# A change to a kernel

A Trainium2 kernel in Tile. Each change is traced through the code before it is run; then its result is given, and at the end why.

## The inputs

From the reference program:

~~~python
D_MODEL = 2048
BATCH = 1
SEQ = 256
DEPTH = 2
N_MEM = 256
GRID_W = 64
HEAD_DIM = 128
MIX_WIDTH = D_MODEL
MEM_HEADS = 4
MEM_WIDTH = MEM_HEADS * HEAD_DIM
TOK_WIDTH = MIX_WIDTH - MEM_WIDTH
CHUNK = 128
A_GROUPS = TOK_WIDTH // HEAD_DIM
A_GROUP_DIM = HEAD_DIM
Q_HEADS = TOK_WIDTH // HEAD_DIM
KV_HEADS = 4
Q_PER_KV = Q_HEADS // KV_HEADS
KV_WIDTH = KV_HEADS * HEAD_DIM
Q_BLOCK = 128
ROPE_THETA = 10000.0
ROPE_PAIRS = HEAD_DIM // 4
D_FF = ((8 * D_MODEL // 3 + 255) // 256) * 256
N_MIXERS = 2
N_A = (DEPTH + 1) // 2
N_B = DEPTH // 2
EPS = 1e-6
kernel_name = "hybrid_gmlp_axial_gqa_memory_encoder"
_drawn_inputs = setup_inputs
def setup_inputs(seed: int = 0) -> dict:
    key = jax.random.key(seed)
    ks = jax.random.split(key, 20)
    f32 = jnp.float32
    def nrm(k, shape, fan_in):
        return jax.random.normal(k, shape, f32) * (fan_in ** -0.5)
    def gain(k, shape):
        return 1.0 + 0.02 * jax.random.normal(k, shape, f32)
    return {
        "x": jax.random.normal(ks[0], (BATCH, SEQ, D_MODEL), f32),
        "mem": jax.random.normal(ks[1], (BATCH, N_MEM, D_MODEL), f32),
        "g_mix": gain(ks[2], (DEPTH, D_MODEL)),
        "g_ffn": gain(ks[3], (DEPTH, D_MODEL)),
        "w_in_a": nrm(ks[4], (N_A, D_MODEL, 2 * TOK_WIDTH + MEM_WIDTH), D_MODEL),
        "g_v_a": gain(ks[5], (N_A, TOK_WIDTH)),
        "w_spatial": nrm(ks[6], (N_A, A_GROUPS, CHUNK, CHUNK), CHUNK),
        "b_spatial": 0.02 * jax.random.normal(ks[7], (N_A, A_GROUPS, CHUNK), f32),
        "w_in_b": nrm(ks[8], (N_B, D_MODEL, TOK_WIDTH + 2 * KV_WIDTH + MEM_WIDTH), D_MODEL),
        "g_q_b": gain(ks[9], (N_B, HEAD_DIM)),
        "g_k_b": gain(ks[10], (N_B, HEAD_DIM)),
        "g_mem": gain(ks[11], (DEPTH, D_MODEL)),
        "w_mem_kv": nrm(ks[12], (DEPTH, D_MODEL, 2 * MEM_WIDTH), D_MODEL),
        "g_mq": gain(ks[13], (DEPTH, HEAD_DIM)),
        "g_mk": gain(ks[14], (DEPTH, HEAD_DIM)),
        "w_out": nrm(ks[15], (DEPTH, MIX_WIDTH, D_MODEL), MIX_WIDTH),
        "w_gate_up": nrm(ks[16], (DEPTH, D_MODEL, 2 * D_FF), D_MODEL),
        "w_down": nrm(ks[17], (DEPTH, D_FF, D_MODEL), D_FF),
    }
def setup_inputs(seed=0):
    import zlib
    import numpy as np
    out = dict(_drawn_inputs(seed))
    spreads = {}
    factors = {'g_mix': 3.162,
     'g_ffn': 3.025,
     'g_v_a': 4.681,
     'b_spatial': 4.845,
     'g_q_b': 8.0,
     'g_k_b': 8.0,
     'g_mem': 8.0,
     'g_mq': 8.0,
     'g_mk': 8.0}
    for name, (base, spread) in spreads.items():
        noise = np.random.default_rng([zlib.crc32(name.encode()), seed]).standard_normal(out[name].shape)
        drawn = base * np.exp(spread * noise) if base else spread * noise
        out[name] = __import__('jax').numpy.asarray(drawn.astype(out[name].dtype))
    for name, factor in factors.items():
        out[name] = (out[name] * factor).astype(out[name].dtype)
    return out
~~~

## The kernel

This version passes the check below.

~~~python
from contextlib import ExitStack
import numpy as np
import concourse.bass as bass
import concourse.tile as tile
from concourse import mybir
from concourse.masks import make_identity
from concourse._compat import with_exitstack
F32 = mybir.dt.float32
F32R = mybir.dt.float32r
U16 = mybir.dt.uint16
AF = mybir.ActivationFunctionType
ALU = mybir.AluOpType
AX = mybir.AxisListType
P = 128
D = 2048
S = 256
DEPTH = 2
HD = 128
TOK = 1536
MEMW = 512
DFF = 5632
GRID_W = 64
ROPE_THETA = 10000.0
EPS = 1e-6
NB = 512
NT = S // P
KD = D // P
KC2 = 2
KC4 = 4
MIX_TILES = 36
FFN_TILES = 26
W_TILES = 3
RAW_TILES = 4
KC3 = 3
COLUMNS = ("mix", "ffn", "mem")
class Parts:
    def __init__(self):
        self.ap, self.whole = {}, {}
    def put(self, kc, t, hi, lo):
        self.ap[kc, t] = (hi, lo)
    def get(self, kc, t):
        return self.ap[kc, t]
@with_exitstack
def encoder(ctx: ExitStack, tc: tile.TileContext, x, x_t, mem, mem_t, columns, w_in_a, g_v_a, spatial_t, w_in_b,
            g_q_b, g_k_b, w_mem_kv, g_mq, g_mk, w_out, w_gate_up, w_down, rope_c, rope_s, out):
    nc = tc.nc
    PS = bass.MemoryType.PSUM
    const = ctx.enter_context(tc.tile_pool(name="const", bufs=1))
    xp = ctx.enter_context(tc.tile_pool(name="xp", bufs=1))
    hp = ctx.enter_context(tc.tile_pool(name="hp", bufs=16))
    wp = ctx.enter_context(tc.tile_pool(name="wp", bufs=W_TILES))
    kp = ctx.enter_context(tc.tile_pool(name="kp", bufs=2))
    sp = ctx.enter_context(tc.tile_pool(name="sp", bufs=4))
    psa = ctx.enter_context(tc.tile_pool(name="psa", bufs=4, space=PS))
    room = {}
    uid = [0]
    def nm(s):
        uid[0] += 1
        return f"{s}_{uid[0]}"
    def big(dt=F32, shape=None):
        return room["p"].tile(shape or [P, NB], dt, tag="a", name=nm("a"))
    def small(n, long=False):
        return sp.tile([P, n], F32, tag=f"{'r' if long else 's'}{n}", name=nm(f"s{n}"), bufs=8 if long else 6)
    def open_rooms(scope, name, tiles, banks):
        room["p"] = scope.enter_context(tc.tile_pool(name=name, bufs=tiles, reuse_waits="tile"))
        room["m"] = scope.enter_context(tc.tile_pool(name=f"ps_{name}", bufs=4 // banks, space=PS))
        room["banks"] = banks
    def banks2():
        return room["m"].tile([P, 2, NB], F32, tag="m", name=nm("m"))
    def misc():
        if room["banks"] == 2:
            return banks2()[:, 0]
        return room["m"].tile([P, NB], F32, tag="m", name=nm("m"))
    def v4(a):
        return a.rearrange("p (c n) -> p c n", n=P)
    def bcast4(col):
        return col.unsqueeze(2).to_broadcast([P, 4, P])
    junk = kp.tile([P, 2 * P], F32, name="junk", bufs=1)
    clock = [0]
    queue = []
    def later(delay, fn):
        queue.append((clock[0] + delay, len(queue), fn))
    def tick():
        clock[0] += 1
        run_due(clock[0])
    def run_due(until):
        while True:
            due = sorted(q for q in queue if q is not None and q[0] <= until)
            if not due:
                return
            queue[due[0][1]] = None
            due[0][2]()
    def flush():
        run_due(1 << 30)
    ident = const.tile([P, P], F32, name="ident")
    make_identity(nc, ident)
    mhalf = const.tile([P, 8], F32, name="mhalf")
    nc.gpsimd.memset(mhalf, -0.5)
    X2 = [[xp.tile([P, 2, NB], F32, name=f"x_{t}_{i}") for i in range(2)] for t in range(NT)]
    X = [[X2[t][j // 2][:, j % 2] for j in range(4)] for t in range(NT)]
    def load_x(t, j):
        nc.sync.dma_start(X[t][j], x[0, t * P:(t + 1) * P, j * NB:(j + 1) * NB])
    cols = const.tile([P, len(COLUMNS) * 32 + 12], F32, name="cols")
    bcol = cols[:, len(COLUMNS) * 32:]
    def gslice(kind, l):
        at = 32 * COLUMNS.index(kind) + 16 * l
        return cols[:, at:at + 16]
    ghead, rope_t = {}, {}
    def held(tile, behind):
        nc.gpsimd.tensor_scalar(tile, behind, 1.0, 0.0, ALU.mult, ALU.add)
    def load_tables(l, behind=None):
        names = [(f"mq{l}", g_mq[l], True), (f"mk{l}", g_mk[l], False)]
        if l:
            names += [("q", g_q_b[0], True), ("k", g_k_b[0], False)]
            r = big()
            for i, (key, src) in enumerate((("c", rope_c), ("s", rope_s))):
                rope_t[key] = v4(r)[:, NT * i:NT * i + NT]
                nc.gpsimd.dma_start(rope_t[key], src.rearrange("(t p) d -> p t d", p=P))
        t = big()
        for i, (key, src, query) in enumerate(names):
            ghead[key] = t[:, i * P:(i + 1) * P]
            if behind is not None:
                held(ghead[key][:, :1], behind)
            nc.gpsimd.dma_start(ghead[key], src.partition_broadcast(P))
            if query:
                nc.gpsimd.tensor_scalar(ghead[key], ghead[key], HD ** -0.5, 0.0, ALU.mult, ALU.add)
    def rsqrt_mean(ss, n, width, r=None):
        m = small(n)
        nc.gpsimd.tensor_scalar(m, ss, 1.0 / width, EPS, ALU.mult, ALU.add)
        if r is None:
            r = small(n, long=True)
        nc.gpsimd.tensor_tensor(r, m, mhalf[:, :n], ALU.pow)
        return r
    def split(src, shape):
        hi = big(F32R, shape)
        lo = big(F32R, shape)
        nc.scalar.copy(hi, src)
        nc.vector.tensor_tensor(lo, src, hi.bitcast(F32), ALU.subtract)
        return hi, lo
    def matmul3(out, a, b, start, stop):
        nc.tensor.matmul(out, lhsT=a[0], rhs=b[0], start=start, stop=False)
        nc.tensor.matmul(out, lhsT=a[1], rhs=b[0], start=False, stop=False)
        nc.tensor.matmul(out, lhsT=a[0], rhs=b[1], start=False, stop=stop)
    def transpose4(src, dst):
        for c in range(4):
            nc.tensor.transpose(dst[:, c * P:(c + 1) * P], src[:, c * P:(c + 1) * P], ident)
    def turned(src, ticks, then, over=False):
        a, b = big(F32, [P, 4, P]), big(F32, [P, 4, P])
        planes, back = [i.bitcast(U16).rearrange("p c n -> p (c n)") for i in (a, b)]
        nc.scalar.copy(planes.rearrange("p (h n) -> p h n", h=2), src.bitcast(U16).rearrange("p (n h) -> p h n", h=2))
        nc.scalar.dma_start_transpose(back.rearrange("p (c n) -> p c n", n=P), planes)
        def finish():
            words = src.rearrange("p (c n) -> p c n", c=4) if over else a
            halves = (src.bitcast(U16) if over else planes).rearrange("p (n h) -> p n h", h=2)
            nc.scalar.copy(halves, back.rearrange("p (h n) -> p n h", h=2))
            then(words)
        later(ticks, finish)
    def square_sum(src, out):
        for i in range(2):
            nc.scalar.activation(junk, src[:, 2 * P * i:2 * P * (i + 1)], AF.Square, accum_out=out[:, i:i + 1])
    def norm_piece(src, t, j, g, parts, keep):
        tp = misc()
        transpose4(src, tp)
        gained(tp, t, j, g, parts, keep)
        return tp
    def kept(dt, shape):
        return hp.tile(shape, dt, tag="h", name=nm("h"))
    def gained(tp, t, j, g, parts, keep):
        hi = keep(F32R, [P, 4, P])
        lo = keep(F32R, [P, 4, P])
        for c in range(4):
            gc = g[:, 4 * j + c:4 * j + c + 1]
            nc.scalar.activation(hi[:, c, :], v4(tp)[:, c, :], AF.Copy, scale=gc)
            nc.vector.scalar_tensor_tensor(lo[:, c, :], v4(tp)[:, c, :], gc, hi[:, c, :].bitcast(F32), ALU.mult,
                                           ALU.subtract)
            parts.put(4 * j + c, t, hi[:, c, :], lo[:, c, :])
        parts.whole[j, t] = hi, lo
    def gained_pair(src, i, g, parts, keep):
        hi = keep(F32R, [P, 2, S])
        lo = keep(F32R, [P, 2, S])
        for c in range(2):
            gc = g[:, 2 * i + c:2 * i + c + 1]
            nc.scalar.activation(hi[:, c], src[:, c], AF.Copy, scale=gc)
            nc.vector.scalar_tensor_tensor(lo[:, c], src[:, c], gc, hi[:, c].bitcast(F32), ALU.mult, ALU.subtract)
            for t in range(NT):
                ts = slice(t * P, (t + 1) * P)
                parts.put(2 * i + c, t, hi[:, c, ts], lo[:, c, ts])
    class Norm:
        def __init__(self):
            self.ss = [small(8, long=True) for _ in range(NT)]
        def add(self, src, t, j):
            square_sum(src, self.ss[t][:, 2 * j:2 * j + 2])
        def finish(self, out=(None, None)):
            self.r = []
            for t in range(NT):
                tot = small(1)
                nc.vector.tensor_reduce(tot, self.ss[t], AX.X, ALU.add)
                self.r.append(rsqrt_mean(tot, 1, D, out[t]))
    def halves(raw, n, step=KC4):
        hi = wp.tile([P, KC4, NB], F32R, tag="whi", name=nm("whi"))[:, :n]
        lo = wp.tile([P, KC4, NB], F32R, tag="wlo", name=nm("wlo"))[:, :n]
        for c in range(0, n, step):
            cut = slice(c, min(c + step, n))
            nc.scalar.copy(hi[:, cut], raw[:, cut])
            nc.vector.tensor_tensor(lo[:, cut], raw[:, cut], hi[:, cut].bitcast(F32), ALU.subtract)
        return [(hi[:, c, :], lo[:, c, :]) for c in range(n)]
    class Linear:
        def __init__(self, parts, w, n0, nk=KD):
            self.parts, self.w, self.n0, self.left, self.first, self.raw = parts, w, n0, nk, True, {}
            self.acc = [psa.tile([P, NB], F32, tag="acc", name=nm("acc")) for _ in range(NT)]
        def fetch(self, k0, n, cuts=None, engine=nc.sync):
            if k0 not in self.raw:
                self.raw[k0] = wp.tile([P, KC4, NB], F32, tag="raw", name=nm("raw"), bufs=RAW_TILES)
            for c, m in cuts or [(0, n)]:
                src = self.w[(k0 + c) * P:(k0 + c + m) * P, self.n0:self.n0 + NB]
                engine.dma_start(self.raw[k0][:, c:c + m], src.rearrange("(c p) n -> p c n", p=P))
        def run(self, units, step=KC2):
            for k0, n in units:
                if k0 not in self.raw:
                    self.fetch(k0, n)
                raw = self.raw.pop(k0)
                parts = halves(raw[:, :n], n, step)
                for s in range(0, n, KC2):
                    m = min(KC2, n - s)
                    self.left -= m
                    for t in range(NT):
                        for c in range(m):
                            matmul3(self.acc[t], self.parts.get(k0 + s + c, t), parts[s + c],
                                    self.first and c == 0, self.left == 0 and c == m - 1)
                    self.first = False
                    tick()
            return self.acc
    kd = [(k, KC4) for k in range(0, KD, KC4)]
    def linear(parts, w, n0, units=kd, nk=KD):
        return Linear(parts, w, n0, nk).run(units)
    def activation_sums(a0, a1, apart=False):
        if apart:
            q = room["p"].tile([P, KC3, NB], F32, tag="T", name=nm("T"), bufs=2)[:, 0].rearrange("p (c n) -> p c n", n=P)
        else:
            q = big(F32, [P, 4, P])
        nc.vector.tensor_tensor(q[:, 0], a1[:, 0], a1[:, 1], ALU.subtract)
        nc.vector.tensor_tensor(q[:, 2], a1[:, 0], a0[:, 0], ALU.subtract)
        nc.vector.tensor_tensor(q[:, 1], a0[:, 0], q[:, 0], ALU.subtract)
        nc.vector.tensor_tensor(q[:, 3], a0[:, 1], q[:, 1], ALU.subtract)
        if apart:
            hi, lo = [kp.tile([P, 4, P], F32R, tag="sg", name=nm("sg"), bufs=2) for _ in range(2)]
            nc.scalar.copy(hi, q)
            nc.vector.tensor_tensor(lo, q, hi.bitcast(F32), ALU.subtract)
        else:
            hi, lo = split(q, [P, 4, P])
        return [(hi[:, i, :], lo[:, i, :]) for i in range(4)]
    class Columns(list):
        def __init__(self, whole):
            self.whole = whole
            super().__init__(whole[:, n] for n in range(2))
    class Pair:
        def __init__(self, parts, sums, w, na, nb, order, fast, into=None, onto=None):
            self.parts, self.sums, self.w, self.na, self.nb = parts, sums, w, na, nb
            self.into, self.onto = into, onto
            self.bank, self.two, self.part, self.ready = {}, {}, {}, {}
            self.order, self.fast = order, fast
            some = [i for i in order if i in fast]
            many = len(order) - len(some)
            self.of = {1: len(some), 5: len(some), 6: len(some), 7: len(some), 8: 2 * many}
            self.most = len(some) + 2 * many
            self.inmost = some[-1] if some else None
            self.out = into
        def run(self, follow=None):
            for n, i in enumerate(self.order):
                self.prepare(i)
                if n + 1 < len(self.order):
                    self.prepare(self.order[n + 1])
                elif follow:
                    follow.prepare(follow.order[0])
                (self.seven if i in self.fast else self.eight)(i, *self.ready.pop(i))
                if i == self.inmost:
                    self.inner()
        def prepare(self, i):
            if i in self.ready:
                return
            raw = self.fetch(i)
            self.ready[i] = (raw,)
            if i in self.fast:
                T = room["p"].tile([P, KC3, NB], F32, tag="T", name=nm("T"), bufs=2)
                w01 = raw[:, 0].unsqueeze(1).to_broadcast([P, 2, NB])
                nc.vector.tensor_tensor(T[:, :2], raw[:, 1:4:2], w01, ALU.add)
                nc.vector.tensor_tensor(raw[:, 0], T[:, 0], raw[:, 3], ALU.add)
                nc.vector.tensor_tensor(T[:, 2], raw[:, 0], raw[:, 2], ALU.add)
                self.ready[i] = raw, T
        def fetch(self, i):
            raw = wp.tile([P, KC4, NB], F32, tag="raw", name=nm("raw"), bufs=RAW_TILES)
            rows = slice(2 * i * P, (2 * i + 2) * P)
            for cut, n0 in ((slice(1, 3), self.na), (slice(0, 4, 3), self.nb)):
                nc.sync.dma_start(raw[:, cut], self.w[rows, n0:n0 + NB].rearrange("(c p) n -> p c n", p=P))
            return raw
        def add(self, name, a, b):
            if name not in self.bank:
                if name in (1, 5, 6, 7):
                    both = (1, 6) if name in (1, 6) else (5, 7)
                    self.two[both] = banks2()
                    self.bank.update({one: self.two[both][:, i] for i, one in enumerate(both)})
                else:
                    self.bank[name] = psa.tile([P, NB], F32, tag="acc", name=nm("acc"))
            self.part.setdefault(name, 0)
            self.part[name] += 1
            matmul3(self.bank[name], a, b, self.part[name] == 1, self.part[name] == self.of.get(name, self.most))
        def seven(self, i, raw, T):
            t2, w00, w10, w11 = halves(raw, KC4)
            t1, t3, t4 = halves(T, KC3)
            get, (q5, s2, q7, q3) = self.parts.get, self.sums[i]
            k0, k1 = 2 * i, 2 * i + 1
            inner = [(1, get(k0, 0), w00), (6, s2, t2), (5, q5, t1), (7, q7, t3)]
            outer = [(2, get(k1, 0), w10), (3, q3, w11), (4, get(k1, 1), t4)]
            if self.bank:
                inner, outer = inner[:2] + outer[:2], inner[2:] + outer[2:]
            for some in (inner, outer):
                for name, a, b in some:
                    self.add(name, a, b)
                tick()
        def eight(self, i, raw):
            done = i == self.order[-1]
            w01, w00, w10, w11 = halves(raw, 4)
            get, k0, k1 = self.parts.get, 2 * i, 2 * i + 1
            for t, names in ((0, (2, 3)), (1, (4, 8))):
                for name, pair in zip(names, ((w00, w10), (w01, w11))):
                    self.add(name, get(k0, t), pair[0])
                    self.add(name, get(k1, t), pair[1])
                if done:
                    self.outer(t)
                tick()
        def inner(self):
            b = self.bank
            E = room["p"].tile([P, 4, NB], F32, tag="e", name=nm("e"), bufs=1)
            nc.scalar.copy(E[:, 0], b[1])
            nc.vector.tensor_tensor(E[:, 3], b[6], E[:, 0], ALU.subtract)
            nc.vector.tensor_tensor(E[:, 1:3], self.two[5, 7], E[:, 3:].to_broadcast([P, 2, NB]), ALU.add)
            nc.vector.tensor_tensor(E[:, 3], b[5], E[:, 2], ALU.add)
            if self.into:
                for t in range(NT):
                    later(1 + t, lambda t=t: self.add_inner(E, t))
            self.whole = E
            self.out = self.into or [[E[:, 2 * t + n] for n in range(2)] for t in range(NT)]
        def add_inner(self, E, t):
            o = self.into[t]
            if t:
                nc.vector.tensor_tensor(o[0], o[0], E[:, 2], ALU.subtract)
                nc.vector.tensor_tensor(o[1], o[1], E[:, 3], ALU.add)
            else:
                nc.vector.tensor_tensor(o.whole, o.whole, E[:, :2], ALU.add)
        def outer(self, t):
            o = self.out
            for n, name in enumerate(((2, 3), (4, 8))[t]):
                op = ALU.subtract if name == 4 and not self.into else ALU.add
                nc.vector.tensor_tensor(o[t][n], self.bank[name], o[t][n], op)
            if self.onto:
                nc.gpsimd.dma_start(self.onto[t], self.whole[:, 2 * t:2 * t + 2], accum_op=ALU.add)
    def head_norm(acc, r, gain, rope=False):
        ss = small(8)
        for t in range(NT):
            for h in range(4):
                hs = slice(h * P, (h + 1) * P)
                nc.scalar.activation(junk[:, :P], acc[t][:, hs], AF.Square, scale=r[t],
                                     accum_out=ss[:, 4 * t + h:4 * t + h + 1])
        rh = rsqrt_mean(ss, 8, HD)
        res = []
        for t in range(NT):
            rr = small(4)
            nc.vector.tensor_scalar(rr, rh[:, 4 * t:4 * t + 4], r[t], None, ALU.mult)
            qn = big()
            for h in range(4):
                hs = slice(h * P, (h + 1) * P)
                nc.vector.scalar_tensor_tensor(qn[:, hs], acc[t][:, hs], rr[:, h:h + 1], gain, ALU.mult, ALU.mult)
            if rope:
                q5 = qn.rearrange("p (n a h e) -> p n a h e", a=2, h=2, e=32)
                t1 = big()
                nc.vector.tensor_tensor(v4(t1), v4(qn), rope_t["c"][:, t, :].unsqueeze(1).to_broadcast([P, 4, P]), ALU.mult)
                t2 = big()
                t25 = t2.rearrange("p (n a h e) -> p n a h e", a=2, h=2, e=32)
                rs4 = rope_t["s"][:, t, :].rearrange("p (a h e) -> p a h e", h=2, e=32)
                for h in range(2):
                    nc.vector.tensor_tensor(t25[:, :, :, h, :], q5[:, :, :, 1 - h, :],
                                            rs4[:, :, h, :].unsqueeze(1).to_broadcast([P, 4, 2, 32]), ALU.mult)
                nc.vector.tensor_tensor(t1, t1, t2, ALU.add)
                qn = t1
            res.append(qn)
        return res
    def heads_T(qn):
        hi = [big(F32R, [P, 2, S]) for _ in range(2)]
        lo = [big(F32R, [P, 2, S]) for _ in range(2)]
        for t in range(NT):
            ts = slice(t * P, (t + 1) * P)
            tp = misc()
            transpose4(qn[t], tp)
            for pr in range(2):
                src = v4(tp)[:, 2 * pr:2 * pr + 2, :]
                nc.scalar.copy(hi[pr][:, :, ts], src)
                nc.vector.tensor_tensor(lo[pr][:, :, ts], src, hi[pr][:, :, ts].bitcast(F32), ALU.subtract)
        return hi, lo
    def attend(qn, waits, keys, values, kv_of, kc0, parts, dma=False):
        st = {}
        def head(p, h):
            return p[0][h // 2][:, h % 2, :], p[1][h // 2][:, h % 2, :]
        def queries():
            st["qT"] = heads_T(qn)
        def scores(pr):
            for h in (2 * pr, 2 * pr + 1):
                kp_ = head(keys(), kv_of(h))
                qp_ = head(st["qT"], h)
                sc = misc()
                for t in range(NT):
                    ts = slice(t * P, (t + 1) * P)
                    matmul3(sc[:, t * S:(t + 1) * S], (qp_[0][:, ts], qp_[1][:, ts]), kp_, True, True)
                nmx = small(2)
                nc.vector.tensor_reduce(nmx, sc.rearrange("p (t k) -> p t k", t=NT), AX.X, ALU.max, negate=True)
                pe = big()
                sm = small(2)
                for t in range(NT):
                    nc.scalar.activation(pe[:, t * S:(t + 1) * S], sc[:, t * S:(t + 1) * S], AF.Exp,
                                         bias=nmx[:, t:t + 1], accum_out=sm[:, t:t + 1])
                rcp = small(2)
                nc.vector.reciprocal(rcp, sm)
                for t in range(NT):
                    nc.vector.tensor_scalar(pe[:, t * S:(t + 1) * S], pe[:, t * S:(t + 1) * S], rcp[:, t:t + 1], None,
                                            ALU.mult)
                st["p", h] = pe
        def turn(pr):
            for h in (2 * pr, 2 * pr + 1):
                pn = st["p", h]
                if dma:
                    def halves_of(whole, h=h):
                        hi, lo = split(whole.rearrange("p (t k) n -> p k t n", t=NT), [P, 2, NT, P])
                        st["t", h] = [a.rearrange("p k t n -> p (k t n)") for a in (hi, lo)]
                    turned(pn, 3, halves_of, True)
                    continue
                pt = misc()
                for t in range(NT):
                    for kc in range(2):
                        nc.tensor.transpose(pt[:, kc * S + t * P:kc * S + (t + 1) * P],
                                            pn[:, t * S + kc * P:t * S + (kc + 1) * P], ident)
                st["t", h] = split(pt, [P, NB])
        def weigh(pr):
            V = values()
            po = misc()
            for hh in range(2):
                h = 2 * pr + hh
                kv = kv_of(h)
                phi, plo = st["t", h]
                for kc in range(2):
                    vhi, vlo = V[kc]
                    vs, ks = slice(kv * P, (kv + 1) * P), slice(kc * S, (kc + 1) * S)
                    matmul3(po[:, hh * S:(hh + 1) * S], (vhi[:, vs], vlo[:, vs]), (phi[:, ks], plo[:, ks]),
                            kc == 0, kc == 1)
            hi, lo = split(po.rearrange("p (h s) -> p h s", h=2), [P, 2, S])
            for hh in range(2):
                for t in range(NT):
                    ts = slice(t * P, (t + 1) * P)
                    parts.put(kc0 + 2 * pr + hh, t, hi[:, hh, ts], lo[:, hh, ts])
        later(waits[0], queries)
        for wait, f in zip(waits[1:], (scores, turn, weigh)):
            for pr in range(2):
                later(wait + pr, lambda f=f, pr=pr: f(pr))
    def scaled(acc, r):
        res = []
        for t in range(NT):
            hi = big(F32R)
            lo = big(F32R)
            nc.scalar.activation(hi, acc[t], AF.Copy, scale=r[t])
            nc.vector.scalar_tensor_tensor(lo, acc[t], r[t], hi.bitcast(F32), ALU.mult, ALU.subtract)
            res.append((hi, lo))
        return res
    mem_r = [const.tile([P, 1], F32, name=f"mem_r{t}") for t in range(NT)]
    class Memory:
        def __init__(self, l):
            self.l, self.parts, self.r = l, Parts(), mem_r
            if l == 0:
                self.norm = Norm()
        def prep(self, delay, apart, behind=None):
            def load(i):
                m = big(shape=[P, 2, S])
                if behind:
                    held(m[:, 0, :1], behind.r[0])
                nc.gpsimd.dma_start(m, mem_t[:, 2 * i:2 * i + 2])
                later(3, lambda: gained_pair(m, i, gslice("mem", self.l), self.parts, big))
                if self.l == 0:
                    j, t = i // 2, i % 2
                    rows = big()
                    held(rows[:, :1], behind.r[0])
                    nc.gpsimd.dma_start(rows, mem[0, t * P:(t + 1) * P, j * NB:(j + 1) * NB])
                    later(3, lambda: squares(rows, j, t))
            def squares(rows, j, t):
                self.norm.add(rows, t, j)
                if (j, t) == (3, NT - 1):
                    self.norm.finish(self.r)
            for i in range(8):
                later(delay + apart * i, lambda i=i: load(i))
        def keys(self):
            acc = linear(self.parts, w_mem_kv[self.l], 0)
            kn = head_norm(acc, self.r, ghead[f"mk{self.l}"])
            def turn():
                self.kT = heads_T(kn)
            later(4, turn)
        def values(self):
            self.V = scaled(linear(self.parts, w_mem_kv[self.l], NB), self.r)
        def attend(self, acc, r, parts, waits, dma):
            attend(head_norm(acc, r, ghead[f"mq{self.l}"]), waits, lambda: self.kT, lambda: self.V, lambda h: h, TOK // P,
                   parts, dma)
    def add_residual(acc, j, norm, g, parts, dma):
        def turn(t):
            if dma:
                turned(X[t][j], 2, lambda a: gained(a.rearrange("p c n -> p (c n)"), t, j, g, parts, kept))
            else:
                norm_piece(X[t][j], t, j, g, parts, kept)
            norm.add(X[t][j], t, j)
            if j == 3 and t == NT - 1:
                norm.finish()
        for t in range(NT):
            if acc:
                nc.vector.tensor_tensor(X[t][j], acc[t], X[t][j], ALU.add)
            later(1 + t, lambda t=t: turn(t))
    def residual_turns(j, norm, g, parts):
        add_residual(None, j, norm, g, parts, j < 2)
    hT = Parts()
    norm = Norm()
    for l in range(DEPTH):
        scope = ExitStack()
        open_rooms(scope, f"mix{l}", MIX_TILES, 1)
        cat = Parts()
        m = Memory(l)
        if l == 0:
            w = w_in_a[0]
            v = [[None] * 3 for _ in range(NT)]
            sb = [[None] * 3 for _ in range(NT)]
            ssv = [small(6, long=True) for _ in range(NT)]
            rv = [None] * NT
            wsT = [None] * 3
            gv = [None] * 3
            def load_spatial(i):
                wsT[i] = big()
                nc.gpsimd.dma_start(v4(wsT[i]), spatial_t[i])
                gv[i] = big()
                nc.gpsimd.dma_start(gv[i], g_v_a[0, i * NB:(i + 1) * NB].partition_broadcast(P))
            def gate_rms(t):
                tot = small(1)
                nc.vector.tensor_reduce(tot, ssv[t], AX.X, ALU.add)
                rv[t] = rsqrt_mean(tot, 1, TOK)
                for c in range(3):
                    nc.vector.scalar_tensor_tensor(v[t][c], v[t][c], rv[t], gv[c], ALU.mult, ALU.mult)
            def gate(t, c):
                sps = misc()
                for g in range(4):
                    gs = slice(g * P, (g + 1) * P)
                    nc.tensor.matmul(sps[:, gs], lhsT=wsT[c][:, gs], rhs=v[t][c][:, gs], start=True, stop=True)
                sb[t][c] = v[t][c]
                nc.vector.tensor_tensor(v4(sb[t][c]), v4(sps), bcast4(bcol[:, 4 * c:4 * c + 4]), ALU.add)
            def turn_u(us, t, c):
                def parts(whole):
                    hi, lo = split(whole, [P, 4, P])
                    for i in range(4):
                        cat.put(4 * c + i, t, hi[:, i, :], lo[:, i, :])
                turned(us, 3, parts, True)
            def load_turned(i):
                turned_x[i] = big(shape=[P, 2, S])
                nc.sync.dma_start(turned_x[i], x_t[:, 2 * i:2 * i + 2])
            def first_piece(i):
                gained_pair(turned_x.pop(i), i, gslice("mix", 0), hT, kept)
            def first_squares(j):
                for t in range(NT):
                    norm.add(X[t][j], t, j)
            def warm_up(n):
                bank = misc()
                for _ in range(n):
                    nc.tensor.matmul(bank[:, :P], lhsT=ident, rhs=ident, start=True, stop=True)
            turned_x = {}
            lin = Linear(hT, w, TOK)
            nc.scalar.dma_start(cols, columns)
            load_turned(0)
            lin.fetch(0, KC4, [(0, 1)], nc.scalar)
            nc.scalar.activation(junk[:, :8], mhalf, AF.Square)
            warm_up(12)
            lin.fetch(0, KC4, [(1, 1)])
            load_turned(1)
            lin.fetch(0, KC4, [(2, 2)])
            for i in (2, 3):
                load_turned(i)
            lin.fetch(4, KC4, [(0, 2), (2, 2)])
            for i in (4, 5):
                load_turned(i)
            first_piece(0)
            first_piece(1)
            lin.run([(0, KC4)], 1)
            lin.fetch(8, KC4, [(0, 2), (2, 2)])
            for i in (6, 7):
                load_turned(i)
            for i in (2, 3):
                first_piece(i)
            lin.run([(4, KC4)])
            lin.fetch(12, KC4, [(0, 2), (2, 2)])
            for i in (4, 5):
                first_piece(i)
            lin.run([(8, KC4)])
            for i in (6, 7):
                first_piece(i)
            lin.run([(12, KC4)])
            acc = lin.acc
            for j in range(4):
                later(j, lambda j=j: [load_x(t, j) for t in range(NT)])
                later(2 + j, lambda j=j: first_squares(j))
            later(6, norm.finish)
            later(7, lambda: load_tables(0, norm.r[0]))
            m.prep(7, 2, norm)
            for i in range(3):
                later(10 + i, lambda i=i: load_spatial(i))
            def gated(c, acc):
                for t in range(NT):
                    v[t][c] = big()
                    nc.scalar.activation(v[t][c], acc[t], AF.Gelu, scale=norm.r[t])
                    square_sum(v[t][c], ssv[t][:, 2 * c:2 * c + 2])
            later(7, lambda: gated(0, acc))
            for c in (1, 2):
                gated(c, linear(hT, w, TOK + c * NB))
            for t in range(NT):
                gate_rms(t)
                for c in range(3):
                    later(3 + 3 * t + c, lambda t=t, c=c: gate(t, c))
            m.attend(linear(hT, w, 2 * TOK), norm.r, cat, (4, 13, 17, 26), True)
            m.keys()
            m.values()
            for c in range(3):
                acc = linear(hT, w, c * NB)
                for t in range(NT):
                    u = big()
                    nc.scalar.activation(u, acc[t], AF.Gelu, scale=norm.r[t])
                    nc.vector.tensor_tensor(u, u, sb[t][c], ALU.mult)
                    later(1 + t, lambda u=u, t=t, c=c: turn_u(u, t, c))
        else:
            w = w_in_b[0]
            own = {}
            load_tables(1)
            m.prep(20, 2)
            acc = linear(hT, w, TOK)
            kn = head_norm(acc, norm.r, ghead["k"], True)
            def turn_k(kn=kn):
                own["k"] = heads_T(kn)
            later(7, turn_k)
            own["v"] = scaled(linear(hT, w, TOK + MEMW), norm.r)
            for c in range(3):
                acc = linear(hT, w, c * NB)
                attend(head_norm(acc, norm.r, ghead["q"], True), (5, 6, 11, 14), lambda: own["k"], lambda: own["v"],
                       lambda h, c=c: (4 * c + h) // 3, 4 * c, cat)
            m.attend(linear(hT, w, TOK + 2 * MEMW), norm.r, cat, (4, 13, 18, 20), False)
            m.keys()
            m.values()
        hF = Parts()
        norm = Norm()
        units = kd if l else [(12, KC4), (0, KC4), (4, KC4), (8, KC4)]
        for j in range(4):
            acc = linear(cat, w_out[l], j * NB, units)
            add_residual(acc, j, norm, gslice("ffn", l), hF, j < 3)
        room.clear()
        scope.close()
        scope = ExitStack()
        open_rooms(scope, f"ffn{l}", FFN_TILES, 2)
        sums = {}
        fast = (0, 1, 2)
        def feature_sums(i):
            j, c = i // 2, 2 * (i % 2)
            whole = []
            for t in range(NT):
                hi, lo = hF.whole[j, t]
                a = big(F32, [P, 2, P])
                nc.vector.tensor_tensor(a, hi[:, c:c + 2].bitcast(F32), lo[:, c:c + 2].bitcast(F32), ALU.add)
                whole.append(a)
            sums[i] = activation_sums(*whole)
        for i in fast:
            later(2 + 2 * i, lambda i=i: feature_sums(i))
        hT = Parts()
        next_norm = Norm()
        for chunk in (range(0, 4), range(4, 8), range(8, 11)):
            aT, aS, half = Parts(), {}, {}
            last = chunk[-1] == 10
            quick = [2 * f + 1 for f in (chunk[:1 + l] if last else (*chunk[:2], chunk[-1]))]
            def turn_a(a, t, f, ticks, aT=aT, aS=aS, half=half, quick=quick, ends=chunk[-1]):
                turned(a, ticks, lambda whole: split_a(whole, t, f, aT, aS, half, quick, ends), True)
            def split_a(whole, t, f, aT, aS, half, quick, ends):
                i = 2 * f + 1
                if i in quick and f < ends:
                    half[i, t] = big(F32, [P, 2, P])
                    nc.scalar.copy(half[i, t], whole[:, 2:4])
                    if t == NT - 1:
                        aS[i] = activation_sums(half[i, 0], half[i, 1])
                hi, lo = split(whole, [P, 4, P])
                if i in quick and f == ends:
                    half[i, t] = whole[:, 2:4]
                    if t == NT - 1:
                        aS[i] = activation_sums(half[i, 0], half[i, 1], True)
                for i in range(4):
                    aT.put(4 * f + i, t, hi[:, i, :], lo[:, i, :])
            pairs = {}
            for f in chunk:
                order, some = ((3, 4, 5, 0, 6, 1, 7, 2), 2) if f == 0 else ((0, 3, 1, 4, 2, 5, 6, 7), 3)
                pairs[f] = Pair(hF, sums, w_gate_up[l], f * NB, DFF + f * NB, order, fast[:some])
            for f, g in pairs.items():
                g.run(pairs.get(f + 1))
                for t in range(NT):
                    a = kp.tile([P, NB], F32, tag="sg", name=nm("sg"), bufs=2)
                    nc.scalar.activation(a, g.out[t][0], AF.Silu, scale=norm.r[t])
                    nc.vector.scalar_tensor_tensor(a, g.out[t][1], norm.r[t], a, ALU.mult, ALU.mult)
                    wait, ticks = (3, 2) if f == chunk[-1] else (11, 3)
                    later(wait + t, lambda a=a, t=t, f=f, ticks=ticks: turn_a(a, t, f, ticks))
            every = [2 * f + c for f in chunk for c in range(2)]
            pairs = []
            for jj in range(2):
                some = quick if l or not last or not jj else []
                order = [i for i in every if i not in some]
                for n, i in enumerate(some):
                    order.insert(1 + n + jj if last else (0, 2, 4 + (not jj))[n], i)
                into = [Columns(X2[t][jj]) for t in range(NT)] if last else None
                onto = None if last else [X2[t][jj] for t in range(NT)]
                pairs.append(Pair(aT, aS, w_down[l], 2 * jj * NB, (2 * jj + 1) * NB, order, some, into, onto))
            for jj, g in enumerate(pairs):
                g.run(None if jj else pairs[1])
                for j in (2 * jj, 2 * jj + 1):
                    if last and l < DEPTH - 1:
                        residual_turns(j, next_norm, gslice("mix", l + 1), hT)
                    elif last:
                        for t in range(NT):
                            parts = 2 if j == 3 and t == NT - 1 else 1
                            for i in range(parts):
                                cs = slice(i * NB // parts, (i + 1) * NB // parts)
                                eng = nc.scalar if i else nc.sync
                                eng.dma_start(out[0, t * P:(t + 1) * P, j * NB + cs.start:j * NB + cs.stop],
                                              X[t][j][:, cs])
        norm = next_norm
        room.clear()
        scope.close()
    flush()
def rope_tables():
    n = HD // 4
    rows, cols = np.divmod(np.arange(S), GRID_W)
    freqs = np.float32(ROPE_THETA) ** (-np.arange(n, dtype=np.float32) / np.float32(n))
    ar = rows.astype(np.float32)[:, None] * freqs
    ac = cols.astype(np.float32)[:, None] * freqs
    c = np.concatenate([np.cos(ar), np.cos(ar), np.cos(ac), np.cos(ac)], axis=-1)
    s = np.concatenate([-np.sin(ar), np.sin(ar), -np.sin(ac), np.sin(ac)], axis=-1)
    return c.astype(np.float32), s.astype(np.float32)
_INS = ["x", "x_t", "mem", "mem_t", "columns", "w_in_a", "g_v_a", "spatial_t", "w_in_b", "g_q_b", "g_k_b", "w_mem_kv",
        "g_mq", "g_mk", "w_out", "w_gate_up", "w_down"]
def laid_out(inputs):
    given = {name: np.asarray(a) for name, a in inputs.items()}
    def turned(a):
        return a[0].T.reshape(KD, P, S).transpose(1, 0, 2)
    given["x_t"], given["mem_t"] = turned(given["x"]), turned(given["mem"])
    vectors = [given[f"g_{kind}"].reshape(2 * KD, P).T for kind in COLUMNS]
    given["columns"] = np.concatenate(vectors + [given["b_spatial"][0].T], axis=1)
    given["spatial_t"] = given["w_spatial"][0].reshape(3, 4, P, P).transpose(0, 3, 1, 2)
    return {name: np.ascontiguousarray(given[name]) for name in _INS}
def kernel(**inputs):
    import concourse.bacc as bacc
    from concourse.bass_utils import run_bass_kernel_spmd
    nc = bacc.Bacc("TRN2", target_bir_lowering=False, num_devices=1)
    given = laid_out(inputs)
    given["rope_c"], given["rope_s"] = rope_tables()
    arrays, args = {}, []
    for name, a in given.items():
        arrays[f"in_{name}"] = a
        args.append(nc.dram_tensor(f"in_{name}", a.shape, mybir.dt.from_np(a.dtype), kind="ExternalInput").ap())
    args.append(nc.dram_tensor("out_0", (1, S, D), F32, kind="ExternalOutput").ap())
    with tile.TileContext(nc, schedule_with_timeline_sim=True) as tc:
        encoder(tc, *args)
    res = run_bass_kernel_spmd(nc, [arrays], core_ids=[0])
    return res.results[0]["out_0"]
~~~

## The check

Each version is built for the chip and then run in the instruction-level simulator with its race detector on. The run must end, and the outputs must be finite and agree with the reference within bounds. A version can fail by a data race, a semaphore race, a deadlock, NaN or inf, wrong values, a read of memory that it has not written, or a refusal by the build. The simulator fills memory that was never written with NaN and refuses most reads of bytes that still belong to an earlier tile. Tile gives a tile its slot at its first write; tiles of one tag take their slots in the order in which the code first writes them, while other ready work may be reordered; a deadlock over slots is found when the kernel is built.

## Change 1, to the kernel above

~~~diff
--- before.py
+++ after.py
@@ -144,15 +144,15 @@
     def transpose4(src, dst):
         for c in range(4):
             nc.tensor.transpose(dst[:, c * P:(c + 1) * P], src[:, c * P:(c + 1) * P], ident)
-    def turned(src, ticks, then, over=False):
+    def turned(src, ticks, then, over=False, copy=nc.scalar.copy):
         a, b = big(F32, [P, 4, P]), big(F32, [P, 4, P])
         planes, back = [i.bitcast(U16).rearrange("p c n -> p (c n)") for i in (a, b)]
-        nc.scalar.copy(planes.rearrange("p (h n) -> p h n", h=2), src.bitcast(U16).rearrange("p (n h) -> p h n", h=2))
+        copy(planes.rearrange("p (h n) -> p h n", h=2), src.bitcast(U16).rearrange("p (n h) -> p h n", h=2))
         nc.scalar.dma_start_transpose(back.rearrange("p (c n) -> p c n", n=P), planes)
         def finish():
             words = src.rearrange("p (c n) -> p c n", c=4) if over else a
             halves = (src.bitcast(U16) if over else planes).rearrange("p (n h) -> p n h", h=2)
-            nc.scalar.copy(halves, back.rearrange("p (h n) -> p n h", h=2))
+            copy(halves, back.rearrange("p (h n) -> p n h", h=2))
             then(words)
         later(ticks, finish)
     def square_sum(src, out):
@@ -384,24 +384,29 @@
                 qn = t1
             res.append(qn)
         return res
-    def heads_T(qn):
+    def heads_T(qn, dma=False):
         hi = [big(F32R, [P, 2, S]) for _ in range(2)]
         lo = [big(F32R, [P, 2, S]) for _ in range(2)]
-        for t in range(NT):
+        def halves_of(t, whole):
             ts = slice(t * P, (t + 1) * P)
-            tp = misc()
-            transpose4(qn[t], tp)
             for pr in range(2):
-                src = v4(tp)[:, 2 * pr:2 * pr + 2, :]
+                src = whole[:, 2 * pr:2 * pr + 2, :]
                 nc.scalar.copy(hi[pr][:, :, ts], src)
                 nc.vector.tensor_tensor(lo[pr][:, :, ts], src, hi[pr][:, :, ts].bitcast(F32), ALU.subtract)
+        for t in range(NT):
+            if dma:
+                turned(qn[t], 3, lambda whole, t=t: halves_of(t, whole), True, nc.vector.tensor_copy)
+            else:
+                tp = misc()
+                transpose4(qn[t], tp)
+                halves_of(t, v4(tp))
         return hi, lo
-    def attend(qn, waits, keys, values, kv_of, kc0, parts, dma=False):
+    def attend(qn, waits, keys, values, kv_of, kc0, parts, dma=None, dma_heads=False):
         st = {}
         def head(p, h):
             return p[0][h // 2][:, h % 2, :], p[1][h // 2][:, h % 2, :]
         def queries():
-            st["qT"] = heads_T(qn)
+            st["qT"] = heads_T(qn, dma_heads)
         def scores(pr):
             for h in (2 * pr, 2 * pr + 1):
                 kp_ = head(keys(), kv_of(h))
@@ -430,7 +435,7 @@
                     def halves_of(whole, h=h):
                         hi, lo = split(whole.rearrange("p (t k) n -> p k t n", t=NT), [P, 2, NT, P])
                         st["t", h] = [a.rearrange("p k t n -> p (k t n)") for a in (hi, lo)]
-                    turned(pn, 3, halves_of, True)
+                    turned(pn, 3, halves_of, True, dma)
                     continue
                 pt = misc()
                 for t in range(NT):
@@ -622,7 +627,7 @@
                 gate_rms(t)
                 for c in range(3):
                     later(3 + 3 * t + c, lambda t=t, c=c: gate(t, c))
-            m.attend(linear(hT, w, 2 * TOK), norm.r, cat, (4, 13, 17, 26), True)
+            m.attend(linear(hT, w, 2 * TOK), norm.r, cat, (4, 13, 17, 26), nc.scalar.copy)
             m.keys()
             m.values()
             for c in range(3):
@@ -636,18 +641,19 @@
             w = w_in_b[0]
             own = {}
             load_tables(1)
-            m.prep(20, 2)
+            m.prep(28, 2)
             acc = linear(hT, w, TOK)
             kn = head_norm(acc, norm.r, ghead["k"], True)
             def turn_k(kn=kn):
-                own["k"] = heads_T(kn)
+                own["k"] = heads_T(kn, True)
             later(7, turn_k)
             own["v"] = scaled(linear(hT, w, TOK + MEMW), norm.r)
             for c in range(3):
                 acc = linear(hT, w, c * NB)
-                attend(head_norm(acc, norm.r, ghead["q"], True), (5, 6, 11, 14), lambda: own["k"], lambda: own["v"],
-                       lambda h, c=c: (4 * c + h) // 3, 4 * c, cat)
-            m.attend(linear(hT, w, TOK + 2 * MEMW), norm.r, cat, (4, 13, 18, 20), False)
+                attend(head_norm(acc, norm.r, ghead["q"], True), ((4, 8, 12, 15), (4, 8, 12, 15), (5, 6, 11, 14))[c],
+                       lambda: own["k"], lambda: own["v"], lambda h, c=c: (4 * c + h) // 3, 4 * c, cat,
+                       None, c < 2)
+            m.attend(linear(hT, w, TOK + 2 * MEMW), norm.r, cat, (4, 13, 18, 20), None)
             m.keys()
             m.values()
         hF = Parts()
~~~

### Trace

1. The diff, in order.
   - `turned` gains `copy=nc.scalar.copy`, which makes both U16 plane copies.
   - `heads_T` gains `dma`. Its split moves into `halves_of`. The DMA path takes two extra `a` tiles per t and no PSUM bank of tag `m`.
   - `attend`: `dma` becomes the copy function or None, and `dma_heads` goes to `heads_T`.
   - `turn` passes `dma` on to `turned`.
   - Layer 0 memory attention passes `nc.scalar.copy`.
   - Layer 1: `m.prep(20, 2)` becomes `m.prep(28, 2)`. Keys and the c = 0, 1 queries turn by DMA. Waits become (4,8,12,15) twice, then (5,6,11,14).

2. Operands of the new copies. `nc.vector.tensor_copy` moves U16 SBUF to SBUF; the Trainium skill's VectorE page says integers are exact below 2^24, so 16-bit halves survive. The transpose is issued by `nc.scalar`, as all others are, so there is still one transposing stream. Layer 0 receives the same function as before. These are legal.

3. Are the keys written before they are read? Let C be the clock when layer 1 starts. A `linear` has four units of two ticks, so 8 ticks. Keys: `head_norm` at C+8, `turn_k` at C+15, `finish` at C+18 writes hi and lo. Queries 0: head_norm C+24, turned C+28, finish C+31, scores C+32. Queries 1: C+32, C+36, C+39, scores C+40. Every finish comes at least one tick before its scores.

4. Memory parts: loads at C+28, 30, ..., 42, and `gained_pair` three ticks later, the last at C+45. `m.keys()` starts at C+48. `cat` for c = 2 is written at C+54 and C+55, before `w_out` at C+64; the memory weigh at C+68 and 69 precedes k = 12 at C+70. All reads follow their writes.

5. Do the 36 slots of tag `a` (`MIX_TILES = 36`) still suffice? Each tile is 2 KiB. Live from C+18: rope r 1, gains 1, keys 4, values 4, so 10. Last uses: r in `head_norm` for c = 2 (C+40); gains at C+56. Key pair 0 holds kv heads 0 and 1; c = 2 uses `(8 + h) // 3` = 2,3,3,3, so those two tiles are last read by c = 1 scores pr 0 at C+40. From then on 7 remain: gains 1, key pair 1 (2), values 4.

6. First trips. C+31: 10, m1, two memory parts, four qT0 tiles, 17 after the finishes. C+36: `turn` for c = 0 replaces pe tiles by hi and lo; C+37 ends at 10 + 8 weights + 2 qn + 2 back tiles + 8 parts + m4 = 31. C+39: weigh frees 4 and adds 2, then gained m4, then finish; the peak is 34. These fit.

7. Middle: C+40. Load m6, weigh c = 0 pr 1 (cat now 4), scores 1 pr 0, then `head_norm` of c = 2. Live before it: 8 + cat 4 + qT1 4 + parts 10 + m5, m6 + pe 2 = 30; its transient adds 4. It fits, and r is then released. C+41 adds two pe, frees qT1, and gains m5; C+42 loads m7; C+43 gains m6. Live: 7 + cat 4 + pe 4 + qn 2 + parts 14 + m7 = 32.

8. C+44, turn 1 pr 0: each pe ends with its transposes, then hi and lo come, net +1 a head: 34. C+45, due in queue order: turn 1 pr 1 (queued at 32), `queries` of c = 2 (queued at 40), gained m7 (queued at 42). The turn reaches 36: 7 + 4 + 8 weights + 2 qn + 14 + 1. Exactly full, and still legal.

9. `queries` of c = 2 uses the TensorE path. Transposes into tp0 and tp1 can run and release both qn: 34 live. Its first writes are hi[0], lo[0], hi[1], lo[1], in that order: hi[0] makes 35, lo[0] 36, and hi[1] finds no slot. The total need is 38.

10. Can other ready work free a slot? m7 is released only by `gained_pair`, whose own tiles come later in tag order than hi[1]. Memory parts wait for `m.keys` and `m.values`, cat for `w_out`, values for the weighs, key pair 1 for scores 2. That leaves the eight weight tiles, released by the matmuls of weigh 1 into `po = misc()`.

11. When may that po be written? Weigh 1 pr 0 is now at C+32+15 = C+47; scores 2 pr 0 is at C+46. In tag `m` (four slots, `bufs=4 // banks` with banks 1) the order is tp0, tp1, sc of h 0, sc of h 1, po. tp0 is not released until its copies into hi[1] and lo[1] are done, and tp1 likewise. Each sc is released only after the exps into pe, and pe is an `a` tile later than hi[1]. So po is fifth of four slots, and waits for hi[1], which waits for po.

12. Does this count also refuse the passing code? There the memory parts are all 16 by C+37, and c = 1 weighs at C+46 and 47. At the same place: 7 + 4 + 8 + 16 = 35, plus qT2 4 makes 39. But weigh 1 pr 0 (queued at 32) precedes scores 2 pr 0 (queued at 40) in the same tick 46, so the order of `m` is tp0, tp1, po. The po fits a third slot, its matmuls run ahead and free 4 tiles, leaving 35. After that, cat's two tiles need 37, yet po of pr 1 stands with po, sc, sc in four slots and frees four more. The passing code therefore closes, by the order that wait 15 instead of 14 has taken away.

13. Weighing. Data order, operands and the transpose stream hold. The fault met is a cycle of slots at C+45: hi[1] of c = 2 needs an `a` slot, the only releasable ones need po, and po needs a bank held by tp0. It does not depend on timing, since both tags are first written in code order. The remaining doubt is the tight count itself. Forecast: the build finds the deadlock.

Verdict before the run: it deadlocks (chance of passing: 27 in 100).

### Result

The version passed the check. It also gave the right result on a Trainium2 chip.

## Why change 1 passed

A near version deadlocked:

~~~text
DeadlockException: Deadlock detected!
Tile m_1533_9124 (needed by I-9125, InstMatmult from kernel.py::141) is waiting for a slot of tag 'm' of pool 'ps_mix1' (bufs=4); all of that tag's slots are held by m_1512_9044, m_1515_9053, m_1520_9070, m_1528_9107.
[cut]
~~~

From that version to this one:

~~~diff
--- before.py
+++ after.py
@@ -651,5 +651,5 @@
             for c in range(3):
                 acc = linear(hT, w, c * NB)
-                attend(head_norm(acc, norm.r, ghead["q"], True), ((4, 8, 13, 16), (4, 8, 13, 16), (5, 6, 11, 14))[c],
+                attend(head_norm(acc, norm.r, ghead["q"], True), ((4, 8, 12, 15), (4, 8, 12, 15), (5, 6, 11, 14))[c],
                        lambda: own["k"], lambda: own["v"], lambda h, c=c: (4 * c + h) // 3, 4 * c, cat,
                        None, c < 2)
~~~

The tightest place is C+45, where `queries` of c = 2 must place four query tiles in the 36 slots of `tag="a"`. Live there: 7 kept tiles, 4 of `cat`, 8 weights, 14 memory parts, m7, making 34. `hi[0]` and `lo[0]` fill it. Both scores of pr 0 read only those two, through `p[0][h // 2]`, into the third and fourth `m` slots. Their matmuls end the two tiles, so `hi[1]` and `lo[1]` enter, both transpose banks empty, and `po` follows. Weigh 1 pr 0, due at C+47, then frees four weights. At the same tick it precedes scores 2 pr 1, because `queue` sorts ties by queueing order.

The near version's 13 put turn 1 pr 1 at C+46, behind the queries of c = 2, and its 16 put that weigh at C+48, behind scores 2 pr 1. Name spacing 3, 5, 8, 5 identifies the tiles: a turned head takes 3 names (`pt`, `hi`, `lo`), a scored head 5 (`sc`, `nmx`, `pe`, `sm`, `rcp`), and 8 adds `raw`, `whi` and `wlo` of the next unit. So m_1512_9044 is the turn of h = 3 of c = 1, and the other three and the waiting m_1533_9124 are scores of c = 2. Live: 7 + 4 + 6 weights + 2 query tiles + 16 parts = 35; that turn's `hi` is the 36th, and its `lo` waits. `po` stands behind m_1533_9124. The deciding rule, order of first writes per tag, comes from the stated check; the slots from the code and message.

The trace in hindsight. Steps 9, 10 and 11 went wrong. Step 9's "The total need is 38" takes four query tiles as live at once, where two are enough. Step 10 says "That leaves the eight weight tiles", which omits `hi[0]` and `lo[0]` of the same queries. It assumed a query set lives as a block of four. The line `return p[0][h // 2][:, h % 2, :], p[1][h // 2][:, h % 2, :]` shows that pr 0 needs only the first pair, which is complete once both transposes are copied and dies with the two score matmuls. Those matmuls need no `pe`. Step 11's "waits for hi[1], which waits for po" is therefore false: `hi[1]` waits for the scores in the third and fourth banks.

Step 12 also adds "qT2 4" as one block. Its "the order that wait 15 instead of 14 has taken away" is true of the passing code: at 35 live, `lo[0]` would find no slot there unless `po` came first. The changed code has 34 live and does not need that order; 15 still leaves weigh 1 pr 0 ahead of scores 2 pr 1. Steps 3 to 6 and step 8 hold on recount. Step 7 counts "qT1 4" as the same block: scores 1 pr 0 has already ended two of the four, so 28 are live and not 30, and its "It fits" stands. The forecast cycle in step 13 does not exist; its "Data order, operands and the transpose stream hold" stands.

To carry over. When shifted waits reorder first writes in two full tags, count each tile's release at its own last reader, per tile rather than per set, and compare which deferred step that frees slots comes before which one that takes them.
